# A change to a kernel

A Trainium2 kernel in Tile. Each change is traced through the code before it is run; then its result is given, and at the end why.

## The inputs

From the reference program:

~~~python
D_MODEL = 1024
BATCH = 1
SEQ = 256
DEPTH = 1
CHUNK = 64
GMLP_BLOCK = 128
GMLP_GROUPS = 4
GMLP_WIDTH = D_MODEL
GMLP_GROUP_DIM = GMLP_WIDTH // GMLP_GROUPS
SB_HEADS = 16
SB_HEAD_DIM = 64
SB_WIDTH = SB_HEADS * SB_HEAD_DIM
SB_QBLOCK = 128
D_FF = 2816
N_BRANCHES = 2
D_IN = 2 * GMLP_WIDTH + 3 * SB_WIDTH + N_BRANCHES * D_MODEL
EPS = 1e-6
DEPTH_2 = 2
N_HEADS = 16
HEAD_DIM = D_MODEL // N_HEADS
D_FF_2 = 4 * D_MODEL
N_A_LAYERS = DEPTH_2 // 2
N_B_LAYERS = DEPTH_2 - N_A_LAYERS
MOBA_BLOCK = 256
MOBA_TOPK = 3
MOBA_Q_CHUNK = 16
FOX_Q_BLOCK = 128
RMS_EPS = 1e-6
NEG_INF = -1e30
_drawn_inputs = setup_inputs
def setup_inputs(seed=0):
    out = dict(first_inputs(seed))
    for name, value in second_inputs(seed + 1).items():
        if name != "x":
            out[name + "_2"] = value
    return out
def setup_inputs(seed=0):
    import zlib
    import numpy as np
    out = dict(_drawn_inputs(seed))
    spreads = {}
    factors = {'b_gate': 5.164,
     'gmlp_ln_g': 4.17,
     'gmlp_ln_b': 3.738,
     'ff2_norm': 2.975,
     'attn_norm_2': 8.0,
     'kv_norm_2': 8.0,
     'mlp_norm_2': 3.553,
     'final_norm_2': 2.854}
    for name, (base, spread) in spreads.items():
        noise = np.random.default_rng([zlib.crc32(name.encode()), seed]).standard_normal(out[name].shape)
        drawn = base * np.exp(spread * noise) if base else spread * noise
        out[name] = __import__('jax').numpy.asarray(drawn.astype(out[name].dtype))
    for name, factor in factors.items():
        out[name] = (out[name] * factor).astype(out[name].dtype)
    return out
~~~

## The kernel

This version passes the check below. Parts that the changes do not touch are left out, as marked.

~~~python
from contextlib import ExitStack
import concourse.bass as bass
import concourse.tile as tile
from concourse import mybir
from concourse._compat import with_exitstack
F32 = mybir.dt.float32
F32R = mybir.dt.float32r
BF = mybir.dt.bfloat16
I32 = mybir.dt.int32
AF = mybir.ActivationFunctionType
OP = mybir.AluOpType
AX = mybir.AxisListType
D = 1024
T = 256
DFF = 2816
DFF2 = 4096
EPS = 1e-6
NEG = -1e30
RAW = 6
# ... lines 20 to 30 stand in the diff
def decoder_kernel(
    ctx: ExitStack,
    tc: tile.TileContext,
    x, ff1_norm, ff1_w_gate, ff1_w_up, ff1_w_down, mix_norm, w_in, b_gate, gmlp_ln_g, gmlp_ln_b,
    gmlp_w_s, gmlp_b_s, w_branch_a, w_branch_b, w_out, ff2_norm, ff2_w_gate, ff2_w_up,
    ff2_w_down, final_norm, attn_norm_2, moba_w_qkv_2, fox_w_q_2, w_o_2, kv_norm_2, w_kv_2,
    w_f_2, b_f_2, mlp_norm_2, w_up_2, w_down_2, final_norm_2,
    out,
):
    nc = tc.nc
    V, S, PE = nc.vector, nc.scalar, nc.tensor
    consts = ctx.enter_context(tc.tile_pool(name="consts", bufs=1))
    raws = ctx.enter_context(tc.tile_pool(name="raws", bufs=RAW))
    whis = ctx.enter_context(tc.tile_pool(name="whis", bufs=HI))
    wlos = ctx.enter_context(tc.tile_pool(name="wlos", bufs=LO))
# ... lines 46 to 59 stand in the diff
        return ap.rearrange("p (a b) -> p a b", a=2)
    def bc2(ap):
        return ap[:, None, :].to_broadcast([128, 2, T])
    halves, units, events, before, between = [], [], {}, {}, {}
    def at(u, fn, *a):
        events.setdefault(int(u), []).append((fn, a))
    def pre(u, fn, *a):
        before.setdefault(int(u), []).append((fn, a))
    def mid(u, fn, *a):
        between.setdefault(int(u), []).append((fn, a))
    def add(g):
        g.u0 = len(units)
        hs = []
        for k0 in range(0, g.ktiles, g.kph):
            hs.append(len(halves))
            halves.append((g, k0))
        n = len(hs) - g.stagger
        units.extend((g, [h]) for h in hs[:n])
        if g.stagger:
            units.append((g, hs[n:]))
        g.u1 = len(units) - 1
        return g
    raw_t, hi_t, lo_t = {}, {}, {}
# ... lines 83 to 89 left out
        t = raws.tile([128, g.kph, g.width], F32, name="raw", tag="raw")
        raw_t[h] = t
        off = 0
        for ap, c0, cols in g.srcs:
# ... lines 94 to 99 left out
    def split_hi(n):
        while state["hi"] <= min(n, len(halves) - 1):
            h = state["hi"]
            state["hi"] += 1
            hi_t[h] = whis.tile([128, 1024], F32R, name="whi", tag="whi")
            S.activation(hi_t[h], raw_t[h].rearrange("p k c -> p (k c)"), AF.Copy)
    def split_lo(n):
        while state["lo"] <= min(n, len(halves) - 1):
            h = state["lo"]
            state["lo"] += 1
            lo_t[h] = wlos.tile([128, 1024], F32R, name="wlo", tag="wlo")
            V.tensor_sub(lo_t[h], raw_t.pop(h).rearrange("p k c -> p (k c)"), raw32(hi_t[h]))
            issue_dma()
# ... lines 113 to 119 stand in the diff
            PE.matmul(dst, lhsT, rhs, start=not g.started[b], stop=stop, skip_group_check=True)
            g.started[b] = True
# ... lines 122 to 141 stand in the diff
                mm(b, g.ps[b], xh, hi_t[h][:, col:col + 512], False)
                mm(b, g.ps[b], xh, lo_t[h][:, col:col + 512], False)
            for ch in chs:
                col = kl * g.width + ch * 512
                b = tok * nch + ch
                mm(b, g.ps[b], xl, hi_t[h][:, col:col + 512], last)
# ... lines 148 to 174 left out
    ident = consts.tile([128, 128], F32)
    V.tensor_scalar(ident, jp, 0.0, None, op0=OP.is_equal)
# ... lines 177 to 179 left out
    def rows(ap, r, n, dst=gains):
# ... lines 181 to 188 left out
    G_FF1, G_MIX, G_FF2, G_FIN, G_AT, G_KV, G_MLP, G_BG = 0, 8, 16, 24, 32, 48, 56, 72
# ... lines 190 to 201 left out
        for dst, ap, pat in (
                (w_s, gmlp_w_s, [[128, 128], [128 * 128, 4], [1, 128]]),
                (bs_bc, gmlp_b_s, [[0, 128], [128, 4], [1, 128]]),
                (wf_raw, w_f_2, [[16, 128], [128 * 16, 8], [1, 16]]),
                (bf_col, b_f_2, [[1, 16], [1, 1]])):
            nc.sync.dma_start(dst, bass.AP(tensor=ap.tensor, offset=ap.offset, ap=pat))
    gcol = consts.tile([128, 128], F32)
    gfa = consts.tile([128, 8], F32)
    ones = consts.tile([128, 128], F32)
# ... lines 211 to 216 left out
    xT = consts.tile([128, 8, T], F32)
# ... lines 218 to 225 left out
    def late_consts():
# ... lines 227 to 236 left out
        V.tensor_scalar(maskA[:, 128:256], jp, 0.0, NEG, op0=OP.is_gt, op1=OP.mult)
        V.tensor_scalar(maskA[:, 256:384], jp, 0.0, NEG, op0=OP.is_gt, op1=OP.mult)
    def w_s_prep(ring):
        p = bank(ring)
        for g in range(4):
# ... lines 242 to 274 stand in the diff
            else:
                for j in range(2):
                    k = 2 * b + j
# ... lines 278 to 304 stand in the diff
        def d():
            r = R["r"]
            V.reciprocal(r, r)
            if not two:
                e(r)
# ... lines 310 to 316 stand in the diff
        def d3(ks):
            for k in ks:
                V.scalar_tensor_tensor(xT[:, k, :], xT[:, k, :], gcol[:, G_FIN + k:G_FIN + k + 1], R["r"],
                                       op0=OP.mult, op1=OP.mult)
        def e(r):
            R["bc"] = r
            if cols:
                rq = smalls.tile([128, T], F32, name="rq", tag="rq", bufs=1)
                V.tensor_scalar(rq, r, 0.125, None, op0=OP.mult)
                R["q"] = rq
        def f():
            r = R["bc"]
            p = bank(ring)
            for t in range(2):
                PE.transpose(p[:, t * 128:(t + 1) * 128], r[:, t * 128:(t + 1) * 128], ident)
# ... lines 332 to 342 stand in the diff
            pre(v + 4, d)
            for i in range(4):
                pre(v + 5 + i, d3, (2 * i, 2 * i + 1))
        else:
            pre(v + 1, d)
        if cols:
            at(v + 3, f)
    def colsof(base, i=0):
        return gcol[:, base + 8 * i:base + 8 * i + 8]
# ... lines 352 to 446 stand in the diff
        t, ch = divmod(b, 2)
        S.activation(cur["gv"][:, t, ch * 512:(ch + 1) * 512], gv.ps[b], AF.Gelu, scale=R["col"][:, t:t + 1])
# ... lines 449 to 457 stand in the diff
            t, g = divmod(i, 4)
            st = smalls.tile([128, 6], F32, name="st", tag="st", bufs=4)
            V.bn_stats(st, cur["gv"][:, t, g * 256:(g + 1) * 256])
            V.bn_aggr(mv[:, i, :], st)
        rs = smalls.tile([128, 8], F32, name="lnr", tag="lnr", bufs=1)
        S.activation(rs, mv[:, :, 1], AF.Sqrt, bias=eps, scale=1.0)
        V.reciprocal(rs, rs)
        lnp["mv"], lnp["rs"] = mv, rs
    def ln_apply(hf, t):
        for g in (2 * hf, 2 * hf + 1):
            i = 4 * t + g
            xg = cur["gv"][:, t, g * 256:(g + 1) * 256]
            V.tensor_scalar(xg, xg, lnp["mv"][:, i, 0:1], lnp["rs"][:, i:i + 1],
                            op0=OP.subtract, op1=OP.mult)
        c = slice(hf * 512, (hf + 1) * 512)
# ... lines 473 to 481 stand in the diff
                PE.matmul(p[:, (2 * j + n) * 128:(2 * j + n + 1) * 128],
# ... lines 483 to 506 stand in the diff
        cur.pop(("qk", gi), None)
        for i in range(2):
            t = v2(temp(name="qkt")[:, :512])
            V.tensor_mul(t, v2(g.ps[i]), bc2(R["q"] if i == 0 else R["bc"]))
            S.activation(qk[:, 2 * i], t, AF.Copy)
            ts.append(t)
        def b():
            for i in range(2):
                V.tensor_sub(qk[:, 2 * i + 1], ts[i], raw32(qk[:, 2 * i]))
            cur["qk", gi] = qk
# ... lines 517 to 522 left out
    def qkv_groups(ring, wq, q0, wk, k0, wv, v0, kin, slots, vslot, wait=0):
        def xin(k, nt):
            return hn_in(k, nt) if nt < 2 else kin(k, nt)
        qs = []
        def qk(gi):
            g = add(Group(ring, [(wq, q0 + 256 * gi, 256), (wk, k0 + 256 * gi, 256)], 8, xin))
            g.ev = max(g.u1, qs[0].u0 + wait + gi if qs else g.u0 + wait)
            at(g.ev, qk_evac, g.ev, g, gi, slots)
            qs.append(g)
        def vg(ch):
            g = add(Group(ring, [(wv, v0 + 512 * ch, 512)], 8, kin, tok=True))
            at(g.u1, v_evac, g, ch, vslot)
            vs.append(g)
        vs = []
        qk(0)
        qk(1)
        vg(0)
        qk(2)
        vg(1)
        qk(3)
        return qs, vs
    def pair_units(qs, vs, step, lag, first=1):
# ... lines 545 to 554 left out
    def pv(u, p, w, O, name):
        vv = cur["v"]
        for h in range(2):
            c = (2 * p + h) * 64
            PE.matmul(O[64 * h:64 * h + 64, 0:256], vv[:, 0, c:c + 64], w[:, h * 384:h * 384 + 256],
                      start=True, stop=False, skip_group_check=True)
        for h in range(2):
# ... lines 562 to 572 stand in the diff
            for h in range(2):
                rw = slice(64 * h, 64 * h + 64)
                PE.matmul(banks[h][:, c:c + n], left[i][rw, cl:cl + 128], right[j][rw, cr:cr + n],
                          start=start and i + j == 0, stop=i == 1, skip_group_check=True)
# ... lines 577 to 584 stand in the diff
        for h in range(2):
            PE.matmul(v2(hb[h])[:, :, 0:128], identb, maskS, start=False, stop=True, skip_group_check=True)
            V.tensor_scalar(a[:, h * 384:h * 384 + 384], hb[h][:, :384], 30.0, None, op0=OP.min)
        sb[p, "a"] = a
    def stick_2(p):
        a = sb[p, "a"]
        S.activation(a, a, AF.Exp)
        S.activation(a, a, AF.Ln, bias=one)
    def stick_2b(p):
        hb = sb[p]
# ... lines 595 to 604 left out
    def stick_3(p):
        hb = sb[p]
        w = temp(name="sw")
        for h in range(2):
            o = h * 384
            for i, s in enumerate(sb[p, "s"]):
                PE.matmul(hb[h][:, :384], tri, s[:, o:o + 384], start=False, stop=False, skip_group_check=True)
            for i, s in enumerate(sb[p, "s"]):
                PE.matmul(hb[h][:, 128:256], nones, s[:, o + 256:o + 384], start=False, stop=i == 1,
                          skip_group_check=True)
            S.activation(w[:, o:o + 384], hb[h][:, :384], AF.Exp)
# ... lines 616 to 630 stand in the diff
        at(u + 3, stick_3, p)
        at(u + 4, stick_4, u + 4, p)
    def brA_evac(g, i, b):
        n0 = 4 * i + 2 * b
        ga = cur["gate", 0][:, n0:n0 + 2, :]
        V.tensor_mul(ga, ga, v2(g.ps[b]))
    for i, g in enumerate(brA):
        for b in range(2):
# ... lines 639 to 669 stand in the diff
        mx = smalls.tile([128, 2, 2], F32, name="mx", tag="mx", bufs=3)
        for h in range(2):
            if ct is not None:
                PE.matmul(hb[h][:, 128:384], identb, maskF, start=False, stop=True, skip_group_check=True)
            ts = terms(2 * p + h)
            for j, (a, b) in enumerate(((0, 256), (256, 384))):
# ... lines 676 to 684 left out
    def soft_2(p):
# ... lines 686 to 688 left out
        cols = ((0, 256), (256, 384), (384, 640), (640, 768))
# ... lines 690 to 697 left out
    def soft_3(p):
        hb = sb[p]
# ... lines 700 to 712 left out
    def moba_bias(h):
# ... lines 714 to 718 left out
            bt = cur["bias", 3] = consts.tile([128, 384], F32, name="bias15")
        V.scalar_tensor_tensor(bt, dist, -slopes[h], maskA, op0=OP.mult, op1=OP.add)
    def moba_terms(h):
        bt = cur["bias", h // 5][:, h % 5, :] if h < 15 else cur["bias", 3]
        return bt[:, :256], bt[:, 256:]
    def fox_terms(h):
        ncb = cur["ncb"][h // 8][:, h % 8, :]
        return ncb, ncb[:, :128]
    def soft_attention(qs, vs, ring, name, terms, first, ct=None):
        for p, u in enumerate(pair_units(qs, vs, 2, 2, first)):
            at(u, soft_1, ring, p, terms, ct)
            at(u, soft_2, p)
# ... lines 731 to 782 stand in the diff
        fx["p"] = p
    def fox_f2():
        fv, av = temp(name="f")[:16, :T], temp(name="fa")[:16, :T]
        V.tensor_mul(fv, fx["p"][:16, :T], R["bc"][:16, :])
        V.tensor_scalar(fv, fv, bf_col[:, 0:1], None, op0=OP.add)
        V.tensor_scalar(av, fv, -30.0, None, op0=OP.max)
        S.activation(av, av, AF.Exp, scale=-1.0)
        S.activation(av, av, AF.Ln, bias=one[:16])
# ... lines 791 to 793 left out
    def fox_f3():
        fv, av = fx["f"]
        cpad = fx["cpad"]
        V.scalar_tensor_tensor(fv, av, -1.0, fv, op0=OP.mult, op1=OP.min)
        V.tensor_tensor_scan(cpad[:16, :T], one[:16].to_broadcast([16, T]), fv, 0.0, OP.mult, OP.add)
        V.tensor_scalar(cpad[:16, T:512], cpad[:16, :T], -1.0, None, op0=OP.mult)
        ch, cl = temp(F32R, name="cph"), temp(F32R, name="cpl")
        split(ch[:, :T], cl[:, :T], cpad[:, T:512])
# ... lines 802 to 808 stand in the diff
        for t in range(2):
            V.tensor_copy(ct[:, 1 - t, :], p[:, t * 128:t * 128 + 16])
        cur["ct"] = ct
# ... lines 812 to 819 stand in the diff
                    PE.matmul(p[:, i * T:(i + 1) * T], sel[:, h, :], s[:, :T], start=c == 0, stop=c == 1,
                              skip_group_check=True)
            dst = cur["ncb"][b // 4][:, 2 * b % 8:2 * b % 8 + 2, :]
            S.activation(dst, v2(p), AF.Copy)
    u = qs[0].u0
    at(u, fox_f0)
    at(u + 2, fox_f1)
    pre(u + 5, S.preload_act_table_set, "natural_log_exp_and_others")
    pre(u + 5, fox_f2)
    pre(u + 7, fox_f3)
# ... lines 830 to 854 stand in the diff
        for t in range(2):
            sss.append(smalls.tile([128, 3], F32, name="ss", tag="ss", bufs=2))
            rs.append(smalls.tile([128, 1], F32, name="fr", tag="fr", bufs=2))
            V.memset(sss[t], 0.0)
        def add(t, hf, n=1):
            w = 512 // n
            for i in range(n):
                c = hf * 512 + i * w
                xh = fin["x"][:, t, c:c + w]
                V.tensor_add(xh, xh, last.ps[2 * t + hf][:, i * w:(i + 1) * w])
                S.activation(fin["sq"][:, c:c + w], xh, AF.Square, accum_out=sss[t][:, hf + i:hf + i + 1])
# ... lines 866 to 894 left out
    at(last.u1 - 3, S.preload_act_table, AF.Sqrt)
    at(last.u1, finish)
    issue_dma()
    load_x(256, 256)
    issue_dma()
    load_x(512, 512)
# ... lines 901 to 912 stand in the diff
        state["hi"] = state["lo"] = 1
        wh, wl = whis.tile([128, 1024], F32R, name="whi", tag="whi"), wlos.tile([128, 1024], F32R, name="wlo", tag="wlo")
# ... lines 915 to 925 stand in the diff
                PE.transpose(xps[b][:, j * T + t * 128:j * T + (t + 1) * 128],
                             x_in[:, t, k * 128:(k + 1) * 128], ident)
    def x_bank(b, whi=(), wlo=()):
        if b not in xps:
# ... lines 930 to 943 stand in the diff
    x_turn(0)
    PE.transpose(p[:, :128], gains0[:, :128], ident)
    V.tensor_copy(gcol[:, 0:8], p[:, 0:8])
    warm_up(6)
    x_bank(0, *first_half())
    issue_dma()
    x_bank(1)
    warm_up(6)
    def x_keep():
        for b in range(4):
            if b % 2:
# ... lines 955 to 961 stand in the diff
        PE.transpose(p[:, :128], gains, ident)
        V.tensor_copy(gcol[:, 8:128], p[:, 8:128])
        V.tensor_mul(gfa, gcol[:, G_FIN:G_FIN + 8], gcol[:, G_AT:G_AT + 8])
    at(2, load_consts)
    at(6, all_gains)
    for u in range(len(units)):
        for fn, a in before.get(u, []):
            fn(*a)
        split_hi(units[u][1][-1] + HI - 2)
        split_lo(units[u][1][-1] + LO - 2)
        for fn, a in between.get(u, []):
            fn(*a)
        unit_mm(u)
        for fn, a in events.get(u, []):
# ... lines 976 to 985 left out
def kernel(**inputs):
# ... lines 987 to 993 left out
    for name in _INS:
        a = _np.ascontiguousarray(inputs[name])
        arrays[f"in_{name}_dram"] = a
        args.append(nc.dram_tensor(f"in_{name}_dram", a.shape, _mybir.dt.from_np(a.dtype), kind="ExternalInput").ap())
    for i, (shape, dtype) in enumerate(_OUTS):
        dt = _mybir.dt.from_np(_np.dtype(dtype))
        args.append(nc.dram_tensor(f"out_{i}_dram", shape, dt, kind="ExternalOutput").ap())
# ... lines 1001 to 1005 left out
~~~

## The check

Each version is built for the chip and then run in the instruction-level simulator with its race detector on. The run must end, and the outputs must be finite and agree with the reference within bounds. A version can fail by a data race, a semaphore race, a deadlock, NaN or inf, wrong values, a read of memory that it has not written, or a refusal by the build. The simulator fills memory that was never written with NaN and refuses most reads of bytes that still belong to an earlier tile. Tile gives a tile its slot at its first write; tiles of one tag take their slots in the order in which the code first writes them, while other ready work may be reordered; a deadlock over slots is found when the kernel is built. The race detector takes semaphore waits and drains, with what follows from them, as order. Queue order serves between TensorE's matmuls and transposes, except in the row-tile case below; on another engine it does not order a compute instruction's write after an earlier compute instruction's read, whatever the distance. It also counts as data races, when nothing orders them, two engines on one PSUM bank and 32-partition quadrant, reads included; two matmuls from different row tiles of one tiling mode into one bank and quadrant; and two Pool instructions in which different Q7 cores both read or both write the same 16 partitions, the cores being counted from each operand's start partition. A wait on an engine's compute instruction covers its earlier compute instructions. Most reads of SBUF or PSUM bytes last written under another tensor's name are refused, padding included.

## Change 1, to the kernel above

~~~diff
--- before.py
+++ after.py
@@ -20,11 +20,11 @@
 HI = 5
 LO = 4
 class Group:
-    def __init__(self, ring, srcs, ktiles, xin, tok=False, stagger=0):
+    def __init__(self, ring, srcs, ktiles, xin, tok=False, stagger=0, wide=False):
         self.ring, self.srcs, self.ktiles, self.xin = ring, srcs, ktiles, xin
-        self.tok, self.stagger = tok, stagger
+        self.tok, self.stagger, self.wide = tok, stagger, wide
         self.width = sum(c for _, _, c in srcs)
-        self.banks = self.width // 256
+        self.banks = self.width // (128 if wide else 256)
         self.kph = 1024 // self.width
         self.ps = None
 @with_exitstack
@@ -46,14 +46,20 @@
     big = ctx.enter_context(tc.tile_pool(name="big", bufs=1))
     tmps = ctx.enter_context(tc.tile_pool(name="tmps", bufs=9))
     smalls = ctx.enter_context(tc.tile_pool(name="smalls", bufs=4))
-    psum = ctx.enter_context(tc.tile_pool(name="psum", bufs=4, space=bass.MemoryType.PSUM))
+    psum = ctx.enter_context(tc.tile_pool(name="psum", bufs=2, space=bass.MemoryType.PSUM))
     ctx.enter_context(tc.manual_schedule())
     def slot(i, shape, dt=F32, name="slot"):
         return big.tile(shape, dt, name=f"{name}{i}", tag=f"s{i}")
     def temp(dt=F32, name="tmp"):
         return tmps.tile([128, 768], dt, name=name, tag="tmp")
+    def banks2(ring):
+        return psum.tile([128, 2, 512], F32, name=f"ps{ring}", tag=f"ps{ring}")
     def bank(ring):
-        return psum.tile([128, 512], F32, name=f"ps{ring}", tag=f"ps{ring}")
+        return banks2(ring)[:, 0, :]
+    def flip(ring):
+        return {"A": "B", "B": "A"}[ring]
+    def both(ap):
+        return ap.rearrange("p a t -> p (a t)")
     def raw32(ap):
         return ap.bitcast(F32)
     def v2(ap):
@@ -113,7 +119,8 @@
     def unit_mm(u):
         g, hs = units[u]
         if g.ps is None:
-            g.ps = [bank(g.ring) for _ in range(g.banks)]
+            g.pairs = [banks2(g.ring) for _ in range(g.banks // 2)]
+            g.ps = [t[:, i, :] for t in g.pairs for i in range(2)]
             g.started = [False] * g.banks
         seq = [(h, kl) for h in hs for kl in range(g.kph)]
         def mm(b, dst, lhsT, rhs, stop):
@@ -122,20 +129,30 @@
         def ws(h, kl, b, parts=(0, 1, 2)):
             k = halves[h][1] + kl
             last = k == g.ktiles - 1
+            if g.wide:
+                col = kl * g.width + b * 128
+                wh, wl = hi_t[h][:, col:col + 128], lo_t[h][:, col:col + 128]
+                x = g.xin(k, b)
+                if len(parts) == 3:
+                    mm(b, g.ps[b][:, :T], wl, x[:, 0, :], False)
+                    mm(b, g.ps[b], wh, both(x), last)
+                for i in parts if len(parts) == 1 else ():
+                    mm(b, g.ps[b][:, T:] if i == 1 else g.ps[b][:, :T], wl if i == 2 else wh,
+                       x[:, int(i == 1), :], False)
+                return
             for j in range(2):
                 nt = 2 * b + j
                 col = kl * g.width + nt * 128
                 wh, wl = hi_t[h][:, col:col + 128], lo_t[h][:, col:col + 128]
-                xh, xl = g.xin(k, nt)
+                x = g.xin(k, nt)
                 dst = g.ps[b][:, j * T:(j + 1) * T]
                 for i in parts:
-                    mm(b, dst, wl if i == 2 else wh, xl if i == 1 else xh, last and j == 1 and i == 2)
+                    mm(b, dst, wl if i == 2 else wh, x[:, int(i == 1), :], last and j == 1 and i == 2)
         def tsm(h, kl, tok, chs):
             k = halves[h][1] + kl
             last = k == g.ktiles - 1
             nch = g.width // 512
-            xh, xl = g.xin(k, 0)
-            xh, xl = xh[:, tok * 128:(tok + 1) * 128], xl[:, tok * 128:(tok + 1) * 128]
+            xh, xl = (g.xin(k, 0)[:, i, tok * 128:(tok + 1) * 128] for i in range(2))
             for ch in chs:
                 col = kl * g.width + ch * 512
                 b = tok * nch + ch
@@ -242,33 +259,44 @@
             PE.transpose(p[:, g * 128:(g + 1) * 128], w_s[:, g, :], ident)
         V.tensor_copy(wmT, p.rearrange("p (g t) -> p g t", g=4))
         V.memset(wmT[64:128, :, 0:64], 0.0)
-    def hn_tiles():
-        return (big.tile([128, 8, T], F32R, name="hnh", tag="hnh"),
-                big.tile([128, 8, T], F32R, name="hnl", tag="hnl"))
-    def scaled(dst, src, cols, k):
-        hh, hl = dst
-        S.activation(hh[:, k, :], src, AF.Copy, scale=cols[:, k:k + 1])
-        V.scalar_tensor_tensor(hl[:, k, :], src, cols[:, k:k + 1], raw32(hh[:, k, :]),
-                               op0=OP.mult, op1=OP.subtract)
+    def hn_tile():
+        return [big.tile([128, 8, 2, T], F32R, name="hn", tag="hn")]
+    def part(ts, k, i, n=1):
+        per = 8 // len(ts) if len(ts) == 1 else 4
+        v = ts[k // per][:, k % per:k % per + n, i, :]
+        return v if n > 1 else v[:, 0, :]
+    def xpair(ts, k):
+        per = 8 // len(ts) if len(ts) == 1 else 4
+        return ts[k // per][:, k % per]
     def split(hi, lo, src):
         S.activation(hi, src, AF.Copy)
         V.tensor_sub(lo, src, raw32(hi))
-    def resid(g, alpha, outs, banks):
-        for b in banks:
-            xb = xT[:, 2 * b:2 * b + 2, :]
-            V.scalar_tensor_tensor(xb, v2(g.ps[b]), alpha, xb, op0=OP.mult, op1=OP.add)
-            for k in (2 * b, 2 * b + 1):
-                for (hh, _), cols in outs:
-                    S.activation(hh[:, k, :], xT[:, k, :], AF.Copy, scale=cols[:, k:k + 1])
-        for b in banks:
-            for k in (2 * b, 2 * b + 1):
-                for (hh, hl), cols in outs:
-                    V.scalar_tensor_tensor(hl[:, k, :], xT[:, k, :], cols[:, k:k + 1], raw32(hh[:, k, :]),
-                                           op0=OP.mult, op1=OP.subtract)
+    def gather(g, p, name="gs"):
+        t = v2(temp(name=name)[:, :512])
+        S.activation(t, g.pairs[p][:, :, T:], AF.Copy)
+        V.tensor_add(t, g.pairs[p][:, :, :T], t)
+        return t
+    def resid(g, p, n0, alpha, outs):
+        xb = xT[:, n0:n0 + 2, :]
+        if g.wide:
+            t = v2(temp(name="rs")[:, :512])
+            S.activation(t, g.pairs[p][:, :, T:], AF.Copy)
+            V.scalar_tensor_tensor(xb, t, alpha, xb, op0=OP.mult, op1=OP.add)
+            src = g.pairs[p][:, :, :T]
+        else:
+            src = v2(g.ps[p])
+        V.scalar_tensor_tensor(xb, src, alpha, xb, op0=OP.mult, op1=OP.add)
+        for k in (n0, n0 + 1):
+            for ts, cols in outs:
+                S.activation(part(ts, k, 0), xT[:, k, :], AF.Copy, scale=cols[:, k:k + 1])
+        for k in (n0, n0 + 1):
+            for ts, cols in outs:
+                V.scalar_tensor_tensor(part(ts, k, 1), xT[:, k, :], cols[:, k:k + 1], raw32(part(ts, k, 0)),
+                                       op0=OP.mult, op1=OP.subtract)
     R = {}
-    def squares(cols=None):
+    def squares(half, cols=None):
         sq = []
-        for b in range(4):
+        for b in (2 * half, 2 * half + 1):
             t = temp(name="sq")
             if cols is None:
                 S.activation(v2(t[:, :512]), xT[:, 2 * b:2 * b + 2, :], AF.Square)
@@ -278,27 +306,28 @@
                     S.activation(t[:, j * T:(j + 1) * T], xT[:, k, :], AF.Square, scale=cols[:, k:k + 1])
             sq.append(t[:, :512])
         return sq
-    def add_up(acc, sq):
-        V.tensor_add(sq[0], sq[0], sq[1])
-        V.tensor_add(sq[2], sq[2], sq[3])
-        V.tensor_add(sq[0], sq[0], sq[2])
-        V.tensor_add(acc, sq[0][:, :T], sq[0][:, T:])
-    def norm_at(u, ring, two=False, cols=False):
+    def norm_at(u, ring, two=False, cols=False, u0=None):
         n = 512 if two else T
-        def a():
+        gains_of = (None, gcol[:, G_FIN:G_FIN + 8]) if two else (None,)
+        def a0():
             R.clear()
-            R["sq"] = squares()
             R["acc"] = smalls.tile([128, 2, T], F32, name="acc", tag="acc", bufs=1)
+            R["half"] = []
+            for c in gains_of:
+                sq = squares(0, c)
+                V.tensor_add(sq[0], sq[0], sq[1])
+                R["half"].append(sq[0])
+        def a1():
+            R["sq"] = [squares(1, c) for c in gains_of]
         def b():
-            add_up(R["acc"][:, 0, :], R["sq"])
-            if two:
-                R["sq"] = squares(gcol[:, G_FIN:G_FIN + 8])
-        def b2():
-            add_up(R["acc"][:, 1, :], R["sq"])
+            for i, (h, sq) in enumerate(zip(R["half"], R["sq"])):
+                V.tensor_add(sq[0], sq[0], sq[1])
+                V.tensor_add(h, h, sq[0])
+                V.tensor_add(R["acc"][:, i, :], h[:, :T], h[:, T:])
         def c():
             p = bank(ring)
             R["p"] = p
-            PE.matmul(p[:, :n], ones, R["acc"].rearrange("p a t -> p (a t)")[:, :n], start=True, stop=True)
+            PE.matmul(p[:, :n], ones, both(R["acc"])[:, :n], start=True, stop=True)
             r = smalls.tile([128, T], F32, name="rstd", tag="rstd", bufs=2)
             S.activation(r, p[:, :T], AF.Sqrt, bias=eps, scale=1.0 / D)
             R["r"] = r
@@ -310,7 +339,7 @@
         def d2():
             r = smalls.tile([128, T], F32, name="rstd2", tag="rstd", bufs=2)
             S.activation(r, R["p"][:, :T], AF.Copy, scale=EPS)
-            V.tensor_add(r, r, R["p"][:, T:])
+            V.tensor_add(r, r, R["p"][:, T:2 * T])
             S.activation(r, r, AF.Sqrt, bias=eps2, scale=1.0 / D)
             V.reciprocal(r, r)
             e(r)
@@ -332,11 +361,10 @@
             rc = smalls.tile([128, 2], F32, name="rcol", tag="rcol", bufs=2)
             V.tensor_copy(rc, p[:, :T].rearrange("p (t c) -> p t c", t=2)[:, :, 0])
             R["col"] = rc
-        pre(u + 1, a)
-        pre(u + 2, b)
-        if two:
-            pre(u + 3, b2)
-        v = u + 4 if two else u + 3
+        pre(u if u0 is None else u0, a0)
+        pre(u + 1, a1)
+        mid(u + 1, b)
+        v = u + 3 if two else u + 2
         at(v, c)
         if two:
             pre(v + 1, d2)
@@ -352,95 +380,103 @@
     A, B = "A", "B"
     cur = {}
     def hn_in(k, nt):
-        return cur["hn"][0][:, k, :], cur["hn"][1][:, k, :]
+        return xpair(cur["hn"], k)
     def fixed_in(name):
         def f(k, nt):
-            h, l = cur[name]
-            assert (id(h), k) in ready, (name, k)
-            return h[k // 8][:, k % 8, :], l[k // 8][:, k % 8, :]
+            ts = cur[name]
+            assert (id(ts), k) in ready, (name, k)
+            return xpair(ts, k)
         return f
     ready = set()
-    def hidden(name, his, los):
+    def hidden(name, slots):
         def mk():
-            cur[name] = ([slot(i, [128, 8, T], F32R, name=name + "h") for i in his],
-                         [slot(i, [128, 8, T], F32R, name=name + "l") for i in los])
+            cur[name] = [slot(i, [128, 4, 2, T], F32R, name=name) for i in slots]
         return mk
-    def hid(name, nt):
-        h, l = cur[name]
-        return h[nt // 8][:, nt % 8:nt % 8 + 2, :], l[nt // 8][:, nt % 8:nt % 8 + 2, :]
-    def put_hidden(u, name, nt, src, fin=None):
-        hv, lv = hid(name, nt)
+    def put_hidden(u, name, nt, src):
+        ts = cur[name]
         def lo():
-            V.tensor_sub(lv, src, raw32(hv))
-            ready.update((id(cur[name][0]), nt + j) for j in range(2))
-        S.activation(hv, src, AF.Copy)
+            V.tensor_sub(part(ts, nt, 1, 2), src, raw32(part(ts, nt, 0, 2)))
+            ready.update((id(ts), nt + j) for j in range(2))
+        S.activation(part(ts, nt, 0, 2), src, AF.Copy)
         pre(u + 1, lo)
-    def swiglu_evac(u, g, n0, bg, bu, name):
-        r = bc2(R["bc"])
-        t, w = temp(name="gt"), temp(name="ut")
-        tv, uv = v2(t[:, :512]), v2(w[:, :512])
-        V.tensor_mul(tv, v2(g.ps[bg]), r)
-        V.tensor_mul(uv, v2(g.ps[bu]), r)
-        S.activation(tv, tv, AF.Silu)
-        def b():
-            V.tensor_mul(uv, uv, tv)
-            put_hidden(u + 1, name, n0, uv)
-        pre(u + 1, b)
-    def ffn(ring, name, wg, wu, wd, his, los):
-        other = {A: B, B: A}
+    def ffn(ring, name, wg, wu, wd, slots):
         r, first = ring, None
-        for i in range(6):
-            c0 = 512 * i
-            w = min(512, DFF - c0)
-            g = add(Group(r, [(wg, c0, w), (wu, c0, w)], 8, hn_in))
+        for i in range(DFF // 256):
+            g = add(Group(r, [(wg, 256 * i, 256), (wu, 256 * i, 256)], 8, hn_in, wide=True))
             if first is None:
                 first = g
-                at(g.u0, hidden(name, his, los))
-                norm_at(g.u0 or 2, other[r])
-            nb = g.banks // 2
-            for b in range(nb):
-                at(g.u1 + b, swiglu_evac, g.u1 + b, g, 4 * i + 2 * b, b, nb + b, name)
-            r = other[r]
-        return add(Group(r, [(wd, 0, D)], DFF // 128, fixed_in(name), stagger=2))
+                at(g.u0, hidden(name, slots))
+                norm_at(g.u0 or 2, flip(r), u0=None if g.u0 else 3)
+            def gate(g=g):
+                tv = g.gate = gather(g, 0, "gt")
+                V.tensor_mul(tv, tv, bc2(R["bc"]))
+                S.activation(tv, tv, AF.Silu)
+            def up(g=g):
+                uv = g.up = gather(g, 1, "ut")
+                V.tensor_mul(uv, uv, bc2(R["bc"]))
+            def prod(g=g, i=i):
+                V.tensor_mul(g.up, g.up, g.gate)
+                put_hidden(g.ev + 2, name, 2 * i, g.up)
+            g.ev = max(g.u1, 6 if first.u0 == 0 else 0)
+            at(g.ev, gate)
+            at(g.ev + 1, up)
+            pre(g.ev + 2, prod)
+            r = flip(r)
+        return down(r, wd, DFF // 128, fixed_in(name))
+    def down(r, w, ktiles, xin, stagger=2):
+        return [add(Group((r, flip(r))[i], [(w, 512 * i, 512)], ktiles, xin, stagger=i * stagger, wide=True))
+                for i in range(2)]
     g1, u1, d1 = ff1_w_gate[0], ff1_w_up[0], ff1_w_down[0]
-    ff1 = ffn(A, "ffa", g1, u1, d1, (1, 2, 3), (4, 5, 6))
-    def resid_to(g, alpha, bases):
-        def f():
-            outs = []
-            cur["hn"] = hn_tiles()
+    ff1 = ffn(A, "ffa", g1, u1, d1, (1, 2, 3, 4, 5, 6))
+    def resid_to(gs, alpha, bases, second=(8, 2)):
+        outs = []
+        def mk():
+            cur["hn"] = hn_tile()
             outs.append((cur["hn"], bases[0]()))
+        def mk2():
             if len(bases) > 1:
-                cur["hn2"] = (slot(6, [128, 8, T], F32R, name="kvh"), slot(7, [128, 8, T], F32R, name="kvl"))
+                cur["hn2"] = [slot(i, [128, 4, 2, T], F32R, name="kv") for i in second]
                 outs.append((cur["hn2"], bases[1]()))
-            resid(g, alpha, outs, (0, 1))
-            at(g.u1 + 1, resid, g, alpha, outs, (2, 3))
-        at(g.u1, f)
+        first = gs[0]
+        at(first.u1, mk)
+        at(first.u1, mk2)
+        for i in range(4):
+            g = gs[i // 2 if len(gs) > 1 else 0]
+            p = i % 2 if len(gs) > 1 else i
+            at(g.u1 + (p if len(gs) > 1 else i // 2), lambda g=g, p=p, i=i: resid(g, p, 2 * i, alpha, outs))
     resid_to(ff1, 0.5, [lambda: colsof(G_MIX)])
     win = w_in[0]
-    gates = [add(Group((B, A)[i], [(win, 5120 + i * D, D)], 8, hn_in)) for i in range(2)]
-    norm_at(gates[0].u0, A, cols=True)
+    r = flip(ff1[1].ring)
+    gates = []
+    for i in range(4):
+        gates.append(add(Group(r, [(win, 5120 + i * 512, 512)], 8, hn_in, wide=True)))
+        r = flip(r)
+    norm_at(gates[0].u0, flip(gates[0].ring), cols=True)
     at(gates[0].u0 + 1, late_consts)
-    at(gates[0].u0 + 1, w_s_prep, A)
+    at(gates[0].u0 + 1, w_s_prep, flip(gates[0].ring))
     lnp = {}
     def ln_load():
         lnp["t"] = slot(2, [128, 2, D], name="lnp")
         for i, ap in enumerate((gmlp_ln_g, gmlp_ln_b)):
             S.dma_start(lnp["t"][:, i, :], bass.AP(tensor=ap.tensor, offset=ap.offset, ap=[[0, 128], [1, D]]))
     at(gates[0].u0 + 3, ln_load)
-    def gate_evac(g, i, b):
-        if b == 0:
+    def gate_evac(g, q, p):
+        i, nt = q // 2, 4 * (q % 2) + 2 * p
+        if nt == 0:
             cur["gate", i] = slot((0, 7)[i], [128, 8, T], name="gate")
-        t = temp(name="gl")
-        V.tensor_mul(v2(t[:, :512]), v2(g.ps[b]), bc2(R["bc"]))
+        t = gather(g, p, "gl")
+        V.tensor_mul(t, t, bc2(R["bc"]))
         for j in range(2):
-            nt = 2 * b + j
-            S.activation(cur["gate", i][:, nt, :], t[:, j * T:(j + 1) * T], AF.Sigmoid,
-                         bias=gcol[:, G_BG + 8 * i + nt:G_BG + 8 * i + nt + 1])
-    for i, g in enumerate(gates):
-        for b in range(4):
-            at(g.u1 + (b + 1) // 2, gate_evac, g, i, b)
-    gv = add(Group(B, [(win, D, D)], 8, hn_in, tok=True))
-    gu = add(Group(A, [(win, 0, D)], 8, hn_in))
+            S.activation(cur["gate", i][:, nt + j, :], t[:, j, :], AF.Sigmoid,
+                         bias=gcol[:, G_BG + 8 * i + nt + j:G_BG + 8 * i + nt + j + 1])
+    for q, g in enumerate(gates):
+        for p in range(2):
+            at(g.u1 + p, gate_evac, g, q, p)
+    gv = add(Group(r, [(win, D, D)], 8, hn_in, tok=True))
+    gu = []
+    for i in range(2):
+        r = flip(r)
+        gu.append(add(Group(r, [(win, 512 * i, 512)], 8, hn_in, wide=True)))
     def gv_evac(b):
         if b == 0:
             cur["gv"] = slot(8, [128, 2, D], name="gv")
@@ -449,9 +485,9 @@
     def gu_evac(b):
         if b == 0:
             cur["u"] = slot(1, [128, 8, T], name="u")
-        t = temp(name="ul")
-        V.tensor_mul(v2(t[:, :512]), v2(gu.ps[b]), bc2(R["bc"]))
-        S.activation(cur["u"][:, 2 * b:2 * b + 2, :], v2(t[:, :512]), AF.Gelu)
+        t = gather(gu[b // 2], b % 2, "ul")
+        V.tensor_mul(t, t, bc2(R["bc"]))
+        S.activation(cur["u"][:, 2 * b:2 * b + 2, :], t, AF.Gelu)
     def ln_stats():
         mv = smalls.tile([128, 8, 2], F32, name="mv", tag="mv", bufs=1)
         for i in range(8):
@@ -473,9 +509,11 @@
         xt = cur["gv"][:, t, c]
         V.tensor_mul(xt, xt, lnp["t"][:, 0, c])
         V.tensor_add(xt, xt, lnp["t"][:, 1, c])
+    SP = r
     def spatial_pe(b):
-        p = bank(A)
-        cur["sp", b] = p
+        if b % 2 == 0:
+            cur["sp"] = banks2(SP)
+        p = cur["sp", b] = cur["sp"][:, b % 2, :]
         for j in range(2):
             ct = 2 * b + j
             for n in range(2):
@@ -483,24 +521,24 @@
                           cur["gv"][:, n, ct * 128:(ct + 1) * 128], wmT[:, b, :], start=True, stop=True)
     def spatial_evac(u, b):
         if b == 0:
-            cur["ya"] = (slot(3, [128, 8, T], F32R, name="yah"), slot(4, [128, 8, T], F32R, name="yal"))
+            cur["ya"] = [slot(i, [128, 4, 2, T], F32R, name="ya") for i in (3, 4)]
         t = temp(name="sm")
         V.tensor_add(t[:, :512].rearrange("p (a b) -> p a b", a=4),
                      cur["sp", b].rearrange("p (a b) -> p a b", a=4),
                      bs_bc[:, b, None, :].to_broadcast([128, 4, 128]))
         V.tensor_mul(v2(t[:, :512]), v2(t[:, :512]), cur["u"][:, 2 * b:2 * b + 2, :])
-        yh, yl = (y[:, 2 * b:2 * b + 2, :] for y in cur["ya"])
+        yh, yl = (part(cur["ya"], 2 * b, i, 2) for i in range(2))
         S.activation(yh, v2(t[:, :512]), AF.Copy)
         mid(u, V.tensor_sub, yl, v2(t[:, :512]), raw32(yh))
     for b in range(4):
         at(gv.u1 + (b + 1) // 2, gv_evac, b)
-        at(gu.u1 + (b + 1) // 2, gu_evac, b)
+        at(gu[b // 2].u1 + b % 2, gu_evac, b)
     pre(gv.u1 + 4, ln_stats)
     for i in range(4):
         pre(gv.u1 + 5 + i, ln_apply, i // 2, i % 2)
     for b in range(4):
-        at(gu.u1 + 2 + b, spatial_pe, b)
-        pre(gu.u1 + 4 + b, spatial_evac, gu.u1 + 4 + b, b)
+        at(gu[1].u1 + 2 + b, spatial_pe, b)
+        pre(gu[1].u1 + 4 + b, spatial_evac, gu[1].u1 + 4 + b, b)
     def qk_evac(u, g, gi, slots):
         qk = slot(slots[gi % 2], [128, 4, 2, T], F32R, name="qk")
         ts = []
@@ -562,11 +600,11 @@
             c = (2 * p + h) * 64
             PE.matmul(O[64 * h:64 * h + 64, 128:256], vv[:, 1, c:c + 64], w[:, h * 384 + 256:h * 384 + 384],
                       start=False, stop=True, skip_group_check=True)
-        oh, ol = cur[name]
-        S.activation(oh[0][:, p, :], O[:, 0:256], AF.Copy)
+        ts = cur[name]
+        S.activation(part(ts, p, 0), O[:, 0:256], AF.Copy)
         def lo():
-            V.tensor_sub(ol[0][:, p, :], O[:, 0:256], raw32(oh[0][:, p, :]))
-            ready.add((id(oh), p))
+            V.tensor_sub(part(ts, p, 1), O[:, 0:256], raw32(part(ts, p, 0)))
+            ready.add((id(ts), p))
         pre(u + 1, lo)
     def scores(banks, c, n, left, right, cl, cr, start):
         for i, j in ((0, 0), (0, 1), (1, 0)):
@@ -577,8 +615,9 @@
     sb = {}
     def stick_1(ring, p):
         qh, ql, kh, kl = qk_of(p)
-        hb = [bank(ring), bank(ring)]
-        sb[p] = hb
+        hb = banks2(ring)
+        sb[p, "2"] = hb
+        sb[p] = hb = [hb[:, 0, :], hb[:, 1, :]]
         scores(hb, 0, 256, (kh, kl), (qh, ql), 0, 0, True)
         scores(hb, 256, 128, (kh, kl), (qh, ql), 128, 128, False)
         a = temp(name="za")
@@ -616,15 +655,16 @@
         sb[p, "w"] = w
     def stick_4(u, p):
         pv(u, p, sb[p, "w"], sb[p][0], "yb")
-    qs, vs = qkv_groups(B, win, 2048, win, 3072, win, 4096, hn_in, (6, 8), 5)
-    at(qs[0].u1, hidden("yb", (1,), (2,)))
-    brA = [add(Group(B, [(w_branch_a[0], 512 * i, 512)], 8,
-                     lambda k, nt: (cur["ya"][0][:, k, :], cur["ya"][1][:, k, :]))) for i in range(2)]
-    brB = add(Group(B, [(w_branch_b[0], 0, D)], 8, fixed_in("yb"), stagger=2))
+    QR = flip(SP)
+    qs, vs = qkv_groups(QR, win, 2048, win, 3072, win, 4096, hn_in, (6, 8), 5)
+    at(qs[0].u1, hidden("yb", (1, 2)))
+    brA = [add(Group(QR, [(w_branch_a[0], 512 * i, 512)], 8, lambda k, nt: xpair(cur["ya"], k)))
+           for i in range(2)]
+    brB = add(Group(QR, [(w_branch_b[0], 0, D)], 8, fixed_in("yb"), stagger=2))
     pus = pair_units(qs, vs, 3, 3, 10)
     at(pus[0], S.preload_act_table_set, "natural_log_exp_and_others")
     for p, u in enumerate(pus):
-        at(u, stick_1, A, p)
+        at(u, stick_1, SP, p)
         at(u, stick_2, p)
         pre(u + 1, stick_2b, p)
         pre(u + 2, stick_2c, p)
@@ -639,31 +679,32 @@
             at(g.u1, brA_evac, g, i, b)
     def brB_evac(banks):
         if banks[0] == 0:
-            cur["mg"] = ([slot(3, [128, 8, T], F32R, name="mgh")], [slot(4, [128, 8, T], F32R, name="mgl")])
+            cur["mg"] = [slot(i, [128, 4, 2, T], F32R, name="mg") for i in (3, 4)]
         ts = []
+        mg = cur["mg"]
         def lo(i):
             b = banks[i]
-            V.tensor_sub(hid("mg", 2 * b)[1], ts[i], raw32(hid("mg", 2 * b)[0]))
-            ready.update((id(cur["mg"][0]), 2 * b + j) for j in range(2))
+            V.tensor_sub(part(mg, 2 * b, 1, 2), ts[i], raw32(part(mg, 2 * b, 0, 2)))
+            ready.update((id(mg), 2 * b + j) for j in range(2))
         for i, b in enumerate(banks):
             tv = v2(temp(name="mt")[:, :512])
             V.tensor_mul(tv, cur["gate", 1][:, 2 * b:2 * b + 2, :], v2(brB.ps[b]))
             if i:
                 lo(i - 1)
             V.tensor_add(tv, tv, cur["gate", 0][:, 2 * b:2 * b + 2, :])
-            S.activation(hid("mg", 2 * b)[0], tv, AF.Copy)
+            S.activation(part(mg, 2 * b, 0, 2), tv, AF.Copy)
             ts.append(tv)
         lo(1)
     at(brB.u1, brB_evac, (0, 1))
     at(brB.u1 + 1, brB_evac, (2, 3))
-    wout = add(Group(A, [(w_out[0], 0, D)], 8, fixed_in("mg"), stagger=2))
+    wout = down(SP, w_out[0], 8, fixed_in("mg"))
     resid_to(wout, 1.0, [lambda: colsof(G_FF2)])
-    ff2 = ffn(B, "ffb", ff2_w_gate[0], ff2_w_up[0], ff2_w_down[0], (5, 6, 7), (8, 0, 1))
+    ff2 = ffn(flip(wout[1].ring), "ffb", ff2_w_gate[0], ff2_w_up[0], ff2_w_down[0], (5, 6, 7, 8, 0, 1))
     resid_to(ff2, 0.5, [lambda: gfa])
     def soft_1(ring, p, terms, ct=None):
         qh, ql, kh, kl = qk_of(p)
-        hb = [bank(ring), bank(ring)]
-        sb[p] = hb
+        hb = banks2(ring)
+        sb[p] = hb = [hb[:, 0, :], hb[:, 1, :]]
         scores(hb, 0, 256, (qh, ql), (kh, kl), 128, 0, True)
         scores(hb, 256, 128, (qh, ql), (kh, kl), 0, 0, False)
         s = temp(name="sc")
@@ -731,52 +772,53 @@
             (at if any(g.ev == u + 1 for g in qs) else mid)(u + 1, soft_2b, p)
             at(u + 2, soft_3, p)
             at(u + 3, soft_4, u + 3, p, name)
-    def mlp(ring, name, w, his, los):
-        other = {A: B, B: A}
+    def mlp(ring, name, w, slots):
         r = ring
-        for i in range(4):
-            g = add(Group(r, [(w, D * i, D)], 8, hn_in))
+        for i in range(8):
+            g = add(Group(r, [(w, 512 * i, 512)], 8, hn_in, wide=True))
             if i == 0:
-                at(g.u0, hidden(name, his, los))
-                norm_at(g.u0, other[r])
-            def evac(g=g, i=i, b=0):
-                t = temp(name="rl")
-                tv = v2(t[:, :512])
-                V.scalar_tensor_tensor(tv, v2(g.ps[b]), 0.0, bc2(R["bc"]), op0=OP.max, op1=OP.mult)
+                at(g.u0, hidden(name, slots))
+                norm_at(g.u0, flip(r))
+            def evac(g=g, i=i, p=0):
+                tv = gather(g, p, "rl")
+                V.scalar_tensor_tensor(tv, tv, 0.0, bc2(R["bc"]), op0=OP.max, op1=OP.mult)
                 S.activation(tv, tv, AF.Square)
-                pre(g.u1 + b + 1, put_hidden, g.u1 + b + 1, name, 8 * i + 2 * b, tv)
-            for b in range(4):
-                at(g.u1 + b, evac, g, i, b)
-            r = other[r]
+                pre(g.u1 + p + 1, put_hidden, g.u1 + p + 1, name, 4 * i + 2 * p, tv)
+            for p in range(2):
+                at(g.u1 + p, evac, g, i, p)
+            r = flip(r)
         return r
     for h in range(16):
-        at(ff2.u0 + 1 + h, moba_bias, h)
+        at(ff2[0].u0 - 43 + h, moba_bias, h)
     wqkv = moba_w_qkv_2[0]
-    qs, vs = qkv_groups(A, wqkv, 0, wqkv, D, wqkv, 2 * D, hn_in, (1, 7), 0, wait=7)
-    norm_at(qs[0].u0, B, two=True, cols=True)
-    at(qs[0].u1, hidden("oa", (8,), (5,)))
-    wo = add(Group(A, [(w_o_2[0], 0, D)], 8, fixed_in("oa"), stagger=2))
-    soft_attention(qs, vs, B, "oa", moba_terms, 8)
-    resid_to(wo, 1.0, [lambda: colsof(G_MLP)])
-    r = mlp(B, "ma", w_up_2[0], (2, 3, 4, 0), (1, 6, 7, 5))
-    dn = add(Group(r, [(w_down_2[0], 0, D)], 32, fixed_in("ma"), stagger=2))
+    r = flip(ff2[1].ring)
+    qs, vs = qkv_groups(r, wqkv, 0, wqkv, D, wqkv, 2 * D, hn_in, (1, 7), 0, wait=7)
+    norm_at(qs[0].u0, flip(r), two=True, cols=True)
+    at(qs[0].u1, hidden("oa", (8, 5)))
+    wo = add(Group(r, [(w_o_2[0], 0, D)], 8, fixed_in("oa"), stagger=2))
+    soft_attention(qs, vs, flip(r), "oa", moba_terms, 8)
+    resid_to([wo], 1.0, [lambda: colsof(G_MLP)])
+    r = mlp(flip(r), "ma", w_up_2[0], (2, 3, 4, 0, 1, 6, 7, 5))
+    dn = down(r, w_down_2[0], 32, fixed_in("ma"))
     resid_to(dn, 1.0, [lambda: colsof(G_AT, 1), lambda: colsof(G_KV)])
     def kv_in(k, nt):
-        return cur["hn2"][0][:, k, :], cur["hn2"][1][:, k, :]
-    qs, vs = qkv_groups(A, fox_w_q_2[0], 0, w_kv_2, 0, w_kv_2, D, kv_in, (0, 1), 8, wait=5)
-    norm_at(qs[0].u0, B, cols=True)
+        return xpair(cur["hn2"], k)
+    FR = flip(dn[1].ring)
+    FP = flip(FR)
+    qs, vs = qkv_groups(FR, fox_w_q_2[0], 0, w_kv_2, 0, w_kv_2, D, kv_in, (0, 1), 6, wait=5)
+    norm_at(qs[0].u0, FP, cols=True)
     fx = {}
     def fox_f0():
-        fx["wf"] = wf = slot(2, [128, 2, 8, 128], F32R, name="wf")
+        fx["wf"] = wf = slot(7, [128, 2, 8, 128], F32R, name="wf")
         nc.gpsimd.memset(raw32(wf), 0.0)
         split(wf[:, 0, :, 0:16], wf[:, 1, :, 0:16], wf_raw)
         fx["sel"] = sel = slot(3, [128, 16, 128], F32R, name="sel")
         V.tensor_copy(sel, ident[:, 0:16, None].to_broadcast([128, 16, 128]))
     def fox_f1():
         wf = fx["wf"]
-        p = bank(B)
+        p = bank(FP)
         for k in range(8):
-            h, l = kv_in(k, 0)
+            h, l = (kv_in(k, 0)[:, i, :] for i in range(2))
             PE.matmul(p[:, :T], wf[:, 0, k, :], h, start=k == 0, stop=False, skip_group_check=True)
             PE.matmul(p[:, :T], wf[:, 0, k, :], l, start=False, stop=False, skip_group_check=True)
             PE.matmul(p[:, :T], wf[:, 1, k, :], h, start=False, stop=k == 7, skip_group_check=True)
@@ -802,7 +844,7 @@
         fx["cc"] = (fx["sel"], ch, cl)
     def fox_f3b():
         cpad = fx["cpad"]
-        p = bank(B)
+        p = bank(FP)
         for t in range(2):
             PE.transpose(p[:, t * 128:(t + 1) * 128], cpad[:, t * 128:(t + 1) * 128], ident)
         ct = smalls.tile([128, 2, 16], F32, name="ct", tag="ct", bufs=1)
@@ -812,8 +854,9 @@
         cur["ncb"] = [slot(4, [128, 8, T], name="ncb"), slot(5, [128, 8, T], name="ncb")]
     def fox_f4(j):
         sel, ch, cl = fx["cc"]
+        p2 = banks2(FP)
         for b in range(2 * j, 2 * j + 2):
-            p = bank(B)
+            p = p2[:, b % 2, :]
             for i in range(2):
                 h = 2 * b + i
                 for c, s in enumerate((ch, cl)):
@@ -830,25 +873,25 @@
     at(u + 9, fox_f3b)
     for j in range(4):
         at(u + 9 + j, fox_f4, j)
-    at(u + 11, hidden("ob", (2,), (3,)))
-    wo = add(Group(A, [(w_o_2[1], 0, D)], 8, fixed_in("ob"), stagger=2))
-    soft_attention(qs, vs, B, "ob", fox_terms, 12, True)
-    resid_to(wo, 1.0, [lambda: colsof(G_MLP, 1)])
-    r = mlp(B, "mb", w_up_2[1], (8, 0, 1, 4), (5, 6, 7, 3))
+    at(u + 11, hidden("ob", (7, 3)))
+    wo = add(Group(FR, [(w_o_2[1], 0, D)], 8, fixed_in("ob"), stagger=2))
+    soft_attention(qs, vs, FP, "ob", fox_terms, 12, True)
+    resid_to([wo], 1.0, [lambda: colsof(G_MLP, 1)])
+    r = mlp(FP, "mb", w_up_2[1], (8, 0, 1, 4, 5, 6, 7, 3))
     last = add(Group(r, [(w_down_2[1], 0, D)], 32, fixed_in("mb"), tok=True, stagger=4))
     fin = {}
     def x_back():
         fin["x"] = slot(2, [128, 2, D], name="xtok")
-        fin["g"] = big.tile([128, D], F32, name="fing", tag="hnh")
-        fin["sq"] = big.tile([128, D], F32, name="finsq", tag="hnl")
+        gs = big.tile([128, 2, D], F32, name="fings", tag="hn")
+        fin["g"], fin["sq"] = gs[:, 0, :], gs[:, 1, :]
         S.dma_start(fin["g"], bass.AP(tensor=final_norm_2.tensor, offset=final_norm_2.offset,
                                       ap=[[0, 128], [1, D]]))
-        for b in range(4):
-            t, hf = divmod(b, 2)
-            p = bank(A)
-            for k in range(4):
-                PE.transpose(p[:, k * 128:(k + 1) * 128], xT[:, hf * 4 + k, t * 128:(t + 1) * 128], ident)
-            V.tensor_copy(fin["x"][:, t, hf * 512:(hf + 1) * 512], p)
+        for t in range(2):
+            p = banks2(flip(last.ring))
+            for hf in range(2):
+                for k in range(4):
+                    PE.transpose(p[:, hf, k * 128:(k + 1) * 128], xT[:, hf * 4 + k, t * 128:(t + 1) * 128], ident)
+            V.tensor_copy(fin["x"][:, t, :], both(p))
     at(last.u0 + 6, x_back)
     def finish():
         sss, rs, ys = [], [], {}
@@ -901,12 +944,12 @@
     for _ in range(RAW - 2):
         issue_dma()
     S.preload_act_table(AF.Copy)
-    p = bank(A)
-    warm = bank(A)
+    warm2 = banks2(A)
+    p, warm = warm2[:, 0, :], warm2[:, 1, :]
     def warm_up(n):
         for _ in range(n):
             PE.transpose(warm[:, :128], ident, ident)
-    cur["hn"] = hn_tiles()
+    cur["hn"] = hn_tile()
     xps = {}
     def first_half():
         g = halves[0][0]
@@ -915,11 +958,13 @@
         hi_t[0], lo_t[0] = wh, wl
         wh, wl = (t.rearrange("p (k c) -> p k c", c=g.width) for t in (wh, wl))
         w = raw_t.pop(0)
-        parts = [slice(i * 256, i * 256 + 256) for i in range(g.banks)]
+        parts = [slice(i * 128, i * 128 + 128) for i in range(g.banks)]
         return ([lambda c=c: S.activation(wh[:, :, c], w[:, :, c], AF.Copy) for c in parts],
                 [lambda c=c: V.tensor_sub(wl[:, :, c], w[:, :, c], raw32(wh[:, :, c])) for c in parts])
     def x_turn(b):
-        xps[b] = bank(B)
+        if b % 2 == 0:
+            xps["2"] = banks2(B)
+        xps[b] = xps["2"][:, b % 2, :]
         for t in range(2):
             for j in range(2):
                 k = 2 * b + j
@@ -930,14 +975,14 @@
             x_turn(b)
         p = xps[b]
         for j in range(2):
-            S.activation(cur["hn"][0][:, 2 * b + j, :], p[:, j * T:(j + 1) * T], AF.Copy,
+            S.activation(part(cur["hn"], 2 * b + j, 0), p[:, j * T:(j + 1) * T], AF.Copy,
                          scale=gcol[:, 2 * b + j:2 * b + j + 1])
         for fn in whi:
             fn()
         for j in range(2):
             k = 2 * b + j
-            V.scalar_tensor_tensor(cur["hn"][1][:, k, :], p[:, j * T:(j + 1) * T], gcol[:, k:k + 1],
-                                   raw32(cur["hn"][0][:, k, :]), op0=OP.mult, op1=OP.subtract)
+            V.scalar_tensor_tensor(part(cur["hn"], k, 1), p[:, j * T:(j + 1) * T], gcol[:, k:k + 1],
+                                   raw32(part(cur["hn"], k, 0)), op0=OP.mult, op1=OP.subtract)
         for fn in wlo:
             fn()
     warm_up(10)
@@ -955,7 +1000,7 @@
                 V.tensor_copy(xT[:, 2 * b:2 * b + 2, :], v2(xps[b]))
             else:
                 S.activation(xT[:, 2 * b:2 * b + 2, :], v2(xps[b]), AF.Copy)
-    for i, fn in ((2, x_keep), (2, lambda: x_bank(3)), (1, lambda: x_bank(2))):
+    for i, fn in ((2, x_keep), (1, lambda: x_bank(3)), (0, lambda: x_bank(2))):
         events.setdefault(i, []).insert(0, (fn, ()))
     def all_gains():
         p = bank(B)
~~~

### Trace

1. The hunks, in order.
   - `Group`: adds `wide`, with `banks = width // 128`.
   - Pools: `psum` drops to `bufs=2`, each tile now `[128, 2, 512]` F32. `bank` returns half of such a tile. Adds `flip` and `both`.
   - `unit_mm`: allocates `g.pairs`. `ws` gains the wide form and `tsm` slices one operand.
   - hn becomes one `[128, 8, 2, T]` tile. Adds `part`, `xpair`, `gather`; `resid` works per pair.
   - `norm_at`: squares in halves, stages moved earlier.
   - `hidden`, `put_hidden`, `ffn`, `down`, `resid_to`, gates, gv/gu and spatial are regrouped to width 512 on alternating rings.
   - Attention, `mlp`, fox, `x_back` and the prologue are adapted; slot numbers change and `moba_bias` moves.

2. PSUM budget. A `[128, 2, 512]` F32 tile takes 4096 B per partition, two 2 KiB banks. Tags `psA` and `psB` with two slots each make 2 × 2 × 2 = 8 banks, exactly PSUM. It fits, but a ring now holds two tiles where it held four, and every `bank(ring)` consumes a whole pair.

3. Is wide accumulation right? With all three parts, the first call is `mm(b, g.ps[b][:, :T], wl, x[:, 0, :], False)` with start true. The Trainium skill's PSUM page says the first flagged matmul clears the written bits of the whole bank. The next, `mm(b, g.ps[b], wh, both(x), last)`, adds in columns 0..255 (bits set) and overwrites in 256..511 (bits clear). `both(x)` is `[128, 512]`, one bank of output. Later k-tiles add in both halves. `gather` sums `[:, :, :T]` and `[:, :, T:]`, giving wl·xh + wh·xh + wh·xl: the same three products as before. The vector add takes one PSUM input, since the other half was first copied to SBUF by ScalarE. Legal and correct.

4. Indices. `part` with one tile has per = 8, otherwise 4. For nt = 20, tile 5 and index 0..1; six slots cover 22 k-tiles. `resid_to` with two groups: i = 2 uses `gs[1]`, p = 0, n0 = 4, matching weight columns from 512. These agree.

5. Unit numbering in the first ffn. Width 512 gives kph = 1024 // 512 = 2, and ktiles 8 gives halves k0 = 0, 2, 4, 6. Group 0 is therefore units 0..3 on ring A, group 1 units 4..7 on B, group 2 units 8..11 on A. Formerly group 0 had kph 1 and units 0..7. Each wide group has 4 banks, two pairs, so it takes both slots of its ring from its first unit.

6. Who else asks for ring B in units 4..7? `norm_at(g.u0 or 2, flip(r), u0=None if g.u0 else 3)` has u = 2, ring B. Its stages are a0 and a1 at pre 3, b at mid 3, v = u + 2 = 4, so `at(v, c)` runs at unit 4. The loop runs `unit_mm(u)` first and `events.get(u)` after it. `all_gains` at unit 6 also takes `bank(B)`.

7. Run ring B by hand. `x_turn(0)` and `x_turn(2)` take its two slots. `x_keep` is inserted at event 2 and reads them for the last time, so both are free by unit 4. `unit_mm(4)` executes `g.pairs = [banks2(g.ring) for _ in range(g.banks // 2)]` with ring B and writes all four banks for k = 0, 1. Both psB slots are now held. Then c executes `p = bank(ring)` and `PE.matmul(p[:, :n], ones, ...)`, whose first write needs a third psB slot.

8. When does a slot come free? Pair 0 of group 1 is read by `gate`, at g.ev = max(7, 6) = 7, through `gather(g, 0, "gt")`. Pair 1 is read by `up` at unit 8. `gather` itself needs no rstd, so there is no pure data cycle. But it needs the matmuls of units 5, 6 and 7, which add to that same pair. Those sit behind c's matmul on TensorE, which runs matmuls in program order. So c's matmul waits for gather, gather waits for unit 7, and unit 7 waits behind c's matmul.

9. Could reordering escape it? The kernel enters `tc.manual_schedule()`, which suggests the written order is kept. If it is, the build finds the cycle. Only a scheduler free to hoist units 5..7 over c would pass it. On VectorE the group 0 `tensor_mul` by `R["bc"]` at unit 6 also stands ahead of group 1's gather, and bc comes from c; this is a second ring of waits in written order.

10. Do left-out lines 148 to 174 matter? They hold the rest of `unit_mm`. The weight tiles of unit 4 must serve all four banks, since whi has five slots and moves on, so unit 4 writing only one pair would be unusual. That is not visible, but the allocation and group layout are.

11. Does it recur? For gates, `norm_at(gates[0].u0, flip(gates[0].ring), cols=True)` has v = u0 + 2 and `at(v + 3, f)`, which is u0 + 5. `gates[1]` is on that flipped ring and starts at u0 + 4 with both slots. Its first read is at its u1 = u0 + 7. `f` calls `bank(ring)` and transposes at u0 + 5, ahead of units u0 + 6 and u0 + 7: the same shape of cycle. By contrast the second ffn's c at u0 + 2 falls inside its own first group (u0..u0+3), with the other ring not yet taken by group 1, and closes.

12. Slots of `big`. hn2 takes slots 8 and 2 at `dn[0].u1`, while `dn[1]` still reads "ma" tile 0 in slot 2. Only k ≥ 4 lives in slot 2, first written at `dn[1].u1`, after the unit's matmuls, so no cycle arises. "ob" takes (7, 3) at u + 11; the sel tile in slot 3 is last read by `fox_f4(3)` at u + 12, while ob's tile for p ≥ 4 is written later. `moba_bias` begins at ff2[0].u0 − 43, one unit after the second ffn starts (11 × 4 = 44 units), when mg in slots 3 and 4 is dead. Its slot lines are left out.

13. Weighing. The arithmetic and indexing hold. The first fault met is psB at unit 4: a third pair is requested while group 1 holds both and can release neither until later TensorE work. It repeats with `all_gains` at unit 6 and with `f` in the gates. The forecast is a slot deadlock found at build; the doubt is whether the scheduler may hoist work past c.

Verdict before the run: it deadlocks (chance of passing: 14 in 100).

### Result

The version deadlocked.

~~~text
DeadlockException: Deadlock detected!
Tile psB_388 (needed by I-389, InstMatmult from kernel.py::330) is waiting for a slot of tag 'psB' (without tag= or offset=, a tile's tag is its name) of pool 'psum' (bufs=2); all of that tag's slots are held by psB_370, psB_371.
Tile raw_397 (needed by I-398, InstDMACopy from kernel.py::101) is waiting for a slot of tag 'raw' (without tag= or offset=, a tile's tag is its name) of pool 'raws' (bufs=6); all of that tag's slots are held by raw_201, raw_206, raw_254, raw_293, raw_341, raw_367.
If the tiles on a line above must be live at the same time, raise bufs= for their tag or give some of them another tag.
  line 1046, in kernel: with _tile.TileContext(nc) as tc:
~~~

## Trying a fix

Steps 7 and 8 found this fault: psB_388 is the norm's sum tile in `c`, and psB_370 and psB_371 are group 1's pairs. The raw_397 line likely follows from it. Steps 11 and 13 name the same slip in `f` and `all_gains`; each needs a slot free earlier.

~~~diff
--- before.py
+++ after.py
@@ -365,5 +365,5 @@
         pre(u + 1, a1)
         mid(u + 1, b)
-        v = u + 3 if two else u + 2
+        v = u0 if u0 is not None else u + 3 if two else u + 2
         at(v, c)
         if two:
@@ -375,5 +375,5 @@
             pre(v + 1, d)
         if cols:
-            at(v + 3, f)
+            at(v + 1, f)
     def colsof(base, i=0):
         return gcol[:, base + 8 * i:base + 8 * i + 8]
@@ -1004,5 +1004,5 @@
         events.setdefault(i, []).insert(0, (fn, ()))
     def all_gains():
-        p = bank(B)
+        p = bank(A)
         PE.transpose(p[:, :128], gains, ident)
         V.tensor_copy(gcol[:, 8:128], p[:, 8:128])
~~~

`c` now comes at event 3, after `b` at mid 3 and before group 1 takes ring B at unit 4. `f` follows `d` or `d2` one unit after `c`, before `gates[1]`. `all_gains` follows `gate` at event 6, whose gather has freed a psA pair. Fox holds at most two psA tiles at once. The risk is in left-out code: how `unit_mm` passes `parts`, and the slots of `moba_bias`. Chance of passing: 71 in 100.

The patched version passed the check.

The run confirms that the build orders every instruction and that the check passes; no chip ran the patched version. The patch cures the fault: `c` and `f` ask for their slots earlier, and `all_gains` asks on the other ring, where it waits for the gather in `gate`. It gives up the unit between the squares and `c` in the first ffn. No run tested the three hunks apart.

## Why change 1 failed

Under `tc.manual_schedule()`, a helper tile that TensorE writes must not ask for its ring slot while a matmul group holds every slot of that ring, if the group frees one only after matmuls written later than the helper's. It may ask before the group starts, if its last use waits for none of the group's matmuls, or after a slot has been freed. This follows from the slot rule and from the written order of TensorE work. Before the change group 1 took ring B at unit 8, after `c` at event 5 and `all_gains` at 6; `f` at u0 + 6 likewise preceded `gates[1]` at u0 + 8.

On a chip. The build stops while the instructions are being ordered, so no program exists and nothing reaches a chip.

The trace in hindsight. The forecast was right. Steps 5 to 8 decided it and hold. One detail of step 1 is false: `gv` is not regrouped to width 512, since its group still takes `(win, D, D)`, which is 1024 columns. Nothing in the forecast rests on it.

Step 9 read the effect of `tc.manual_schedule()` as a guess; the result shows that no later TensorE work was hoisted past `c` to free a psB slot. Step 10 reasoned about left-out lines of `unit_mm`; the message shows both slots taken by then. Step 12 rests partly on left-out lines for the `moba_bias` tiles.

The further faults, `all_gains` at unit 6 and `f` at `gates[0].u0 + 5`, were not run on their own. The patched version has neither: `all_gains` uses `bank(A)`, and `f` runs at `gates[0].u0 + 3`, before `gates[1]` starts.

To carry over. When a change merges PSUM banks into fewer, larger slots and renumbers units, list for each helper tile the unit at which it asks for its ring, and check that no matmul group then holds every slot of that ring until matmuls issued later.
